# A change to a kernel

A Trainium2 kernel in raw Bass. Each change is traced through the code before it is run; then its result is given, and at the end why.

## The inputs

From the reference program:

~~~python
D_MODEL = 1024
BATCH = 1
SEQ = 1024
DEPTH = 1
DEC_BATCH = 8
DEC_SEQ = 8
PAST_LEN = 1024
PAGE_SIZE = 128
DIL_GROUPS = ((128, 1), (512, 4), (2048, 16))
N_GROUPS = 3
N_SLOTS = 8
HEAD_DIM = 64
ATT_W = N_GROUPS * N_SLOTS * HEAD_DIM
ATT_OUT = N_SLOTS * HEAD_DIM
ROPE_THETA = 10000.0
BAND_BLOCK = 128
D_CONV = D_MODEL
CONV_WIDTH = 3
PEER_HEADS = 8
PEER_N_KEYS = 128
PEER_N_EXPERTS = PEER_N_KEYS * PEER_N_KEYS
PEER_D_KEY = 256
PEER_TOPK = 16
PEER_CHUNK = 128
LN_EPS = 1e-5
DEEPNORM_ALPHA = (2.0 * DEPTH) ** 0.25
DEEPNORM_BETA = (8.0 * DEPTH) ** -0.25
N_IN = 3 * ATT_W + 3 * D_CONV + 2 * D_MODEL
NEG_INF = -1e30
kernel_name = "dilated_conv_peer_hybrid_step"
~~~

The reference program's inputs, by name, type and shape:

~~~text
x_prompt: float32 [1, 1024, 1024]
x_sample: float32 [8, 8, 1024]
cache_kv_w128: float32 [1, 8, 128, 2, 8, 64]
cache_kv_w512: float32 [1, 8, 512, 2, 8, 64]
cache_kv_w2048: float32 [1, 8, 1024, 2, 8, 64]
state_conv: float32 [1, 8, 2, 1024]
w_in: float32 [1, 1024, 9728]
conv_w: float32 [1, 3, 1024]
w_branch_attn: float32 [1, 512, 1024]
w_branch_conv: float32 [1, 1024, 1024]
w_out: float32 [1, 1024, 1024]
ln1_g: float32 [1, 1024]
ln1_b: float32 [1, 1024]
peer_w_q: float32 [1, 1024, 2048]
peer_keys_1: float32 [1, 128, 128]
peer_keys_2: float32 [1, 128, 128]
peer_u: float32 [1, 16384, 1024]
peer_v: float32 [1, 16384, 1024]
ln2_g: float32 [1, 1024]
ln2_b: float32 [1, 1024]
~~~

## The kernel

This version passes the check below. Parts that the changes do not touch are left out, as marked.

~~~python
import math
from contextlib import ExitStack
import numpy as np
import concourse.bass as bass
from concourse import mybir
from concourse.alu_op_type import AluOpType as ALU
ACT = mybir.ActivationFunctionType
F32 = mybir.dt.float32
F32R = mybir.dt.float32r
BF16 = mybir.dt.bfloat16
U32 = mybir.dt.uint32
AX = mybir.AxisListType
P = 128
D = 1024
KD = D // P
SEQ = 1024
DB, DS = 8, 8
# ... lines 18 to 20 left out
PT = SEQ // P
SLOTS, HD, NG = 8, 64, 3
AW = SLOTS * HD
ATT_W = NG * AW
SP = SLOTS // 2
# ... lines 26 to 30 left out
SCALE = HD ** -0.5
HEADS, KEYS, TOPK = 8, 128, 16
NEG = -1e30
LOW = -3.0e38
C_CONV = 3 * ATT_W
GTILES = 4
# ... lines 37 to 49 left out
def load_x(nc, io, k):
    with ExitStack() as c:
        xin = c.enter_context(nc.sbuf_tensor("xin", [P, 2, D], F32))
        ps = c.enter_context(nc.psum_tensor("x_ps", [P, 2, D], F32))
        x_in = [nc.alloc_semaphore(f"x_in{b}") for b in range(2)]
        x_turned, x_hi, x_lo = (nc.alloc_semaphore(n) for n in ("x_turned", "x_hi", "x_lo"))
        consts = nc.alloc_semaphore("consts_in")
# ... lines 57 to 93 left out
def prompt_attn(nc, io, k):
# ... lines 95 to 104 left out
    SR = 3
# ... lines 106 to 119 left out
    with ExitStack() as c:
        def sb(n, s, d=F32):
            return c.enter_context(nc.sbuf_tensor(n, s, d))
        def sem(n):
            return nc.alloc_semaphore(n)
# ... lines 125 to 127 left out
        mask = sb("mask", [P, 8 * P])
# ... lines 129 to 134 left out
        part, fac = sb("den_part", [P, 2, 2, PT, 2]), sb("fac", [P, 2, PT, 2])
        with nc.sbuf_tensor("w_parts_k", [P, 2, KD, W3], F32R) as w2:
            pass
        S = sb("S", [P, SR, 512])
        PTs = sb("PTs", [P, 2, 512])
        O = sb("O_kept", [P, 2, PT, P])
        attS = sb("attS", [P, SEQ])
        ps = c.enter_context(nc.psum_tensor("a_ps", [P, 8, 512], F32))
# ... lines 143 to 149 left out
        s_ready, s_free = sem("s_ready"), sem("s_free")
        p_ready = sem("p_ready")
        pt_ready, pt_done = sem("pt_ready"), sem("pt_done")
# ... lines 153 to 158 left out
        consts = sem("a_consts")
# ... lines 160 to 169 left out
        def _(sp):
            sp.dma_start(cos[:], io["c_cos"].rearrange("p (t c) -> p t c", t=NT)).then_inc(consts, 16)
            sp.dma_start(sin[:], io["c_sin"].rearrange("p (t a c) -> p t a c", t=NT, a=2)).then_inc(consts, 16)
            sp.dma_start(mask[:], io["c_mask_prompt"]).then_inc(consts, 16)
            def load(s, ri):
                for f in range(2):
                    if s * 3 + ri >= 1:
                        sp.wait_ge(w_lo_done, (s * 3 + ri - 1) * 2 + f + 1)
                    for kk in range(4):
                        sp.dma_start(raw[:, f, kk].rearrange("p (g c) -> p g c", g=NG),
                                     w_view[ORDER[ri], s, f, kk]).then_inc(raw_in[f], 16)
            def keep_rows(s, which, buf):
                for g in range(NG):
                    first = (SEQ - min(GROUPS[g][0], SEQ)) // P
                    cols = slice(g * P, (g + 1) * P)
                    dst = kv_prompt[g][0, 0, :, which].rearrange("(t p) (s j) e -> s p t (j e)", p=P, j=2)[s]
                    sp.dma_start(dst, buf[:, first:PT, cols]).then_inc(kv_out, 16)
                    dst = kv_sample[g][0, :, PREV[g] - DS:, which].rearrange("b r (s j) e -> s b r (j e)", j=2)[s]
                    sp.dma_start(dst, buf[:NS, PT, cols]).then_inc(kv_out, 16)
            load(0, 0)
            for s in range(SP):
# ... lines 191 to 208 left out
                def flat(x):
# ... lines 210 to 212 left out
                sp.wait_ge(p_ready, s * NU + NN)
                sp.dma_start(nat[0], flat(mine[:, 0])).then_inc(stat_out[0], 16)
                sp.wait_ge(stat_out[0], 16 * (s + 1))
                sp.dma_start(classes(other[:, 1]), by_class[0]).then_inc(stat_in[0], 16)
                sp.wait_ge(p_ready, s * NU + NU)
                sp.dma_start(by_class[1], classes(mine[:, 1])).then_inc(stat_out[1], 16)
                sp.wait_ge(stat_out[1], 16 * (s + 1))
                sp.dma_start(flat(other[:, 0]), nat[1]).then_inc(stat_in[1], 16)
# ... lines 221 to 233 left out
        def _(act):
            def split_w(s, ri):
                for f in range(2):
                    act.wait_ge(raw_in[f], (s * 3 + ri + 1) * 64)
                    act.activation(parts(ri)[:, 0, 4 * f:4 * f + 4], raw[:, f], ACT.Copy).then_inc(w_hi_done, 1)
            def copy_turn(s, ri, t):
                at = (s * 2 + ri - 1) * PT + t
                dst = (kT, qT)[ri - 1]
                src = ps[:, 3 + t % 2, :W3].rearrange("p (g n) -> p g n", g=NG)
                act.wait_ge(turned, at + 1)
# ... lines 244 to 247 left out
                act.activation(dst[:, 1:].rearrange("p g (c j) -> p g c j", c=NC)[:, :, :, t * J:(t + 1) * J],
                               src[:, 1:].rearrange("p g (j c) -> p g c j", c=NC), ACT.Copy).then_inc(turn_free, 1)
            def exp(s, u):
                kind, where, h = units[u]
                n = len(key_blocks(u)) * P
                st = mine[:, 0, where, h] if kind == "N" else mine[:, 1, r_tile(where), h]
                act.wait_ge(s_free, s * NU + u + 1)
                act.activation(S[:, u % SR, :n], S[:, u % SR, :n], ACT.Exp, bias=st[:, 0:1], scale=-1.0,
                               accum_out=st[:, 1:2]).then_inc(p_ready, 1)
            def copy_probs(s, u):
                n = len(key_blocks(u)) * P
                act.wait_ge(pt_ready, s * NU + u + 1)
                if u >= 2:
                    act.wait_ge(o_ready, s * NU + u - 1)
                act.activation(PTs[:, u % 2, :n], ps[:, 5 + u % 2, :n], ACT.Copy).then_inc(pt_done, 1)
            def weigh_groups(s):
                act.wait_ge(shifted, s + 1)
                act.activation(shift[:], shift[:], ACT.Exp).then_inc(exped, 1)
            def turned_out(s):
                if s >= 1:
                    act.wait_ge(att_out, 16 * s)
                for b in range(2):
                    act.wait_ge(at_ready, 2 * s + b + 1)
                    act.activation(attS[:, b * 512:(b + 1) * 512], ps[:, 3 + b], ACT.Copy).then_inc(at_done, 1)
# ... lines 272 to 293 left out
        def _(dve):
            dve.wait_ge(consts, 48)
# ... lines 296 to 300 left out
            def keep(s, t):
                n = rows_of(t)
                dve.wait_ge(z_ready, z_of(s, 0, t) + 1)
                dve.tensor_copy(vR[:n, t], ps[:n, z_of(s, 0, t) % 3, :W3]).then_inc(z_free, 1)
            def rotate(s, ri, t):
# ... lines 306 to 318 left out
                dve.tensor_tensor(out, out, t4, ALU.add).then_inc(rot_done, 1)
            def mask_scores(s, u):
                kind, where, h = units[u]
                at, n = mask_at(u)
                st = mine[:, 0, where, h] if kind == "N" else mine[:, 1, r_tile(where), h]
                dve.wait_ge(s_ready, s * NU + u + 1)
                if u >= SR:
                    dve.wait_ge(pt_ready, s * NU + u - SR + 1)
                dve.tensor_tensor_reduce(S[:, u % SR, :n], ps[:, u % SR, :n], mask[:, at:at + n], -SCALE, -LOW,
                                         ALU.add, ALU.min, st[:, 0:1]).then_inc(s_free, 1)
            def keep_out(s, u):
# ... lines 330 to 332 left out
                dve.tensor_copy(dst[:, h * HD:(h + 1) * HD], ps[:, OBANK[u % 3], :HD]).then_inc(o_kept, 1)
            def combine(s):
# ... lines 335 to 351 left out
                dve.tensor_tensor(o4, o4, fac[:].rearrange("p w i h -> p (w i h)").unsqueeze(2).to_broadcast([P, 4 * PT, HD]),
                                  ALU.mult).then_inc(scaled, 1)
# ... lines 354 to 384 left out
        def _(pe):
# ... lines 386 to 393 left out
            def turn(s, ri, t):
                at = (s * 2 + ri - 1) * PT + t
                src = kR[:, t] if ri == 1 else qR[:, t % 2]
                pe.wait_ge(rot_done, (s * 2 + ri - 1) * NT + t + 1)
                if at >= 2:
                    pe.wait_ge(turn_free, at - 1)
                for g in range(NG):
                    m = pe.transpose(ps[:, 3 + t % 2, g * P:(g + 1) * P], src[:, g * P:(g + 1) * P], k["ident"][:])
                m.then_inc(turned, 1)
            def scores(s, u):
# ... lines 404 to 410 left out
                for g in ((0,) if kind == "N" else (1, 2)):
                    tiles = [j for gg, j in key_blocks(u) if gg == g]
                    n = len(tiles) * P
                    m = pe.matmul(ps[:, u % SR, off:off + n], qT[h * HD:(h + 1) * HD, g, q * P:(q + 1) * P],
                                  kT[h * HD:(h + 1) * HD, g, tiles[0] * P:tiles[0] * P + n], start=True, stop=True)
                    off += n
                m.then_inc(s_ready, 1)
            def turn_probs(s, u):
                pe.wait_ge(p_ready, s * NU + u + 1)
                if u >= 2:
                    pe.wait_ge(pt_done, s * NU + u - 1)
                for x in range(len(key_blocks(u))):
                    m = pe.transpose(ps[:, 5 + u % 2, x * P:(x + 1) * P], S[:, u % SR, x * P:(x + 1) * P], k["ident"][:])
                m.then_inc(pt_ready, 1)
            def weigh_values(s, u):
                h = units[u][2]
                blocks = key_blocks(u)
                pe.wait_ge(pt_done, s * NU + u + 1)
                if u >= 3:
                    pe.wait_ge(o_kept, s * NU + u - 2)
                if u == 1:
                    pe.wait_ge(turn_free, (s + 1) * 2 * PT)
                for x, (g, j) in enumerate(blocks):
                    v = vR[:, j, h * HD:(h + 1) * HD] if g == 0 else vP[:, j, (g - 1) * P + h * HD:(g - 1) * P + (h + 1) * HD]
                    m = pe.matmul(ps[:, OBANK[u % 3], :HD], PTs[:, u % 2, x * P:(x + 1) * P], v,
                                  start=(x == 0), stop=(x == len(blocks) - 1))
                m.then_inc(o_ready, 1)
            def join(s):
                pe.wait_ge(scaled, s + 1)
                for b in range(2):
                    for i in range(PT // 2):
                        pe.matmul(ps[:, 3 + b, i * P:(i + 1) * P], O[:, 0, b * PT // 2 + i], k["ident"][:],
                                  start=(i == 0), stop=False)
                    for cl in range(NC):
                        m = pe.matmul(ps[:, 3 + b].rearrange("p (j c) -> p c j", c=NC)[:, cl], O[:, 1, r_tile((cl, b))],
                                      k["ident"][:], start=False, stop=(cl == NC - 1))
                    m.then_inc(at_ready, 1)
            for s in range(SP):
                if s >= 1:
                    pe.wait_ge(s_free, s * NU)
                for ri in range(3):
                    pe.wait_ge(w_lo_done, (s * 3 + ri) * 2 + 2)
                    for t in range(NT):
# ... lines 454 to 456 left out
                        if ri == 1 and t == 0 and s >= 1:
                            pe.wait_ge(at_done, 2 * s)
                        if ri >= 1 and t >= 1:
                            turn(s, ri, t - 1)
                pe.wait_ge(z_free, z_of(s, 2, NT - 1) + 1)
                scores(s, 0)
                scores(s, 1)
                for u in range(NU):
                    if u + 2 < NU:
                        scores(s, u + 2)
                    if units[u][0] == "R" and units[u - 1][0] == "N":
                        pe.wait_ge(vp_in, 16 * (s + 1))
                    turn_probs(s, u)
                    if u >= 1:
                        weigh_values(s, u - 1)
                weigh_values(s, NU - 1)
            join(SP - 1)
def sample_attn(nc, io, k):
    CT = 9
    NEW = NG * DS
    W = CT * P + NEW
    COL = [0] + [P + NEW + P * j for j in range(CT - 1)]
    R = SLOTS * DS
    with ExitStack() as c:
        def sb(n, s, d=F32):
# ... lines 482 to 538 stand in the diff
            load_keys(2)
            for b in range(3, DB):
# ... lines 541 to 703 stand in the diff
    NST = 2 * DB
    CS = NST + 3
    AJ, DJ = 3 * NC, 2 * NC
    with ExitStack() as c:
        def sb(n, s, d=F32):
            return c.enter_context(nc.sbuf_tensor(n, s, d))
        def sem(n):
            return nc.alloc_semaphore(n)
        raw = sb("c_raw", [P, 2, KD, P])
        wh, wl = sb("c_wh", [P, 2, KD, P], F32R), sb("c_wl", [P, 2, KD, P], F32R)
        rows, cs, csj = sb("cs_rows", [CS, D]), sb("cs", [P, KD, CS]), sb("csj", [P, CS])
        ci, z = sb("ci", [P, T]), sb("z", [P, T])
        up, us = sb("u_prompt", [P, 2 + SEQ]), sb("u_sample", [P, DB, 2 + DS])
        gate = sb("gate", [P, 2, T])
        ulast, urows = sb("ulast", [P, KD, 2 + NST]), sb("urows", [2 + NST, D])
        ps = c.enter_context(nc.psum_tensor("c_ps", [P, 8, 512], F32))
        raw_in = [sem(f"c_raw_in{b}") for b in range(2)]
        w_hi, w_lo = sem("c_w_hi"), sem("c_w_lo")
        z_ready = sem("c_z_ready")
        z_act, z_dve = sem("z_act"), sem("z_dve")
        gate_out = [sem(f"gate_out{x}") for x in range(2)]
        gate_free = sem("gate_free")
        rows_in, cs_ready, cs_done = sem("rows_in"), sem("cs_ready"), sem("cs_done")
        last_ready, last_done, last_out = sem("last_ready"), sem("last_done"), sem("last_out")
# ... lines 728 to 731 left out
        def _(sp):
            sp.dma_start(rows[:NST], io["state_conv"][0].rearrange("b t d -> (b t) d")).then_inc(rows_in, 16)
            sp.dma_start(rows[NST:], io["conv_w"][0]).then_inc(rows_in, 16)
            with sp.Fori(0, KD // 2) as q:
# ... lines 736 to 743 left out
        def _(pool):
            pool.sem_inc(gate_free, 2)
            with pool.Fori(0, KD) as j:
# ... lines 747 to 749 left out
                for x in range(2):
                    pool.wait_ge(gate_out[x], (j + 1) * 16)
                    pool.sem_inc(gate_free, 1)
        @block.scalar
        def _(act):
            act.sem_inc(z_act, AJ)
            act.wait_ge(cs_ready, 1)
            act.activation(cs[:], ps[:, 7, :KD * CS].rearrange("p (j s) -> p j s", j=KD), ACT.Copy).then_inc(cs_done, 1)
            with act.Fori(0, KD // 2) as q:
                def split(i):
                    act.wait_ge(raw_in[i % 2], (q * NU + (i // 2 + 1)) * 16)
                    act.wait_ge(z_ready, q * (2 * NU * NC) + (NC * i + NC))
                    act.activation(wh[:, i % 2], raw[:, i % 2], ACT.Copy).then_inc(w_hi, 1)
                split(0)
                for i in range(2 * NU):
# ... lines 765 to 771 left out
                    for x, (a, w) in enumerate(CHUNKS):
                        act.wait_ge(z_ready, q * (2 * NU * NC) + (NC * i + x + 1 + 2 * NC))
                        src = ps[:, (i % 2) * NC + x, :w]
                        if m == 0:
                            act.activation(ci[:, a:a + w], src, ACT.Copy).then_inc(z_act, 1)
# ... lines 777 to 779 left out
            for x in range(2):
                act.activation(urows[:, x * 512:(x + 1) * 512], ps[:2 + NST, 6 + x], ACT.Copy).then_inc(last_done, 1)
        @block.vector
        def _(dve):
            dve.sem_inc(w_lo, 2)
            dve.memset(up[:, 0:2], 0.0)
            dve.wait_ge(cs_done, 1)
            with dve.Fori(0, KD // 2) as q:
# ... lines 788 to 791 left out
                for i in range(2 * NU):
# ... lines 793 to 824 left out
                    if m == 2:
                        for x, (a, w) in enumerate(CHUNKS):
                            dve.wait_ge(z_ready, q * (2 * NU * NC) + (NC * i + x + 1 + 2 * NC))
                            dve.tensor_tensor(z[:, a:a + w], ps[:, (i % 2) * NC + x, :w], z[:, a:a + w],
                                              ALU.mult).then_inc(z_dve, 1)
# ... lines 830 to 832 left out
                        dve.tensor_tensor(k["cvl"][:, bass.ds(j, 1)], z[:].unsqueeze(1),
                                          k["cvh"][:, bass.ds(j, 1)].bitcast(F32), ALU.subtract).then_inc(j_done, 1)
                        dve.drain()
        @block.tensor
        def _(pe):
            pe.sem_inc(z_ready, 2 * NC)
# ... lines 839 to 860 left out
def branches(nc, io, k):
    KW = SP + KD
    NC = len(CHUNKS)
    with ExitStack() as c:
        def sb(n, s, d=F32):
            return c.enter_context(nc.sbuf_tensor(n, s, d))
        def sem(n):
            return nc.alloc_semaphore(n)
# ... lines 869 to 874 left out
        ps = c.enter_context(nc.psum_tensor("r_ps", [P, 8, 512], F32))
# ... lines 876 to 902 left out
        def _(act):
            act.sem_inc(mg_free, 2)
            act.wait_ge(att_in, 16 * SP)
            for s in range(SP):
                act.activation(atth[:, s], gate[:, s // 2, s % 2], ACT.Copy).then_inc(att_hi, 1)
            def split(j, x):
                act.wait_ge(raw_in, (j + 1) * 32)
                act.wait_ge(br_ready, j * NC + NC)
                act.activation(wh[:, x], raw[:], ACT.Copy).then_inc(w_hi, 1)
            split(0, 0)
            with act.Fori(0, (KD - 2) // 2) as q:
                for x in range(2):
# ... lines 915 to 918 left out
                    act.sem_inc(mg_free, 1)
# ... lines 920 to 925 left out
        def _(dve):
            dve.sem_inc(w_lo, 1)
            dve.sem_inc(br_done, 2 * NC)
# ... lines 929 to 935 left out
            def merge(j, x, turn):
                dve.wait_ge(gate_in[x], (turn + 1) * 16)
                dve.wait_ge(mg_free, j + 1)
                for y, (a, w) in enumerate(CHUNKS):
# ... lines 940 to 943 left out
                    dve.tensor_tensor(mg[:, x, a:a + w], mg[:, x, a:a + w], tc[:, y, :w], ALU.add).then_inc(br_done, 1)
# ... lines 945 to 953 left out
        def _(pe):
            pe.sem_inc(br_ready, 2 * NC)
# ... lines 956 to 972 left out
class Norm:
    def __init__(self, nc, c, name, gain, bias):
        def sb(n, s):
            return c.enter_context(nc.sbuf_tensor(f"{name}_{n}", s, F32))
        def sem(n):
            return nc.alloc_semaphore(f"{name}_{n}")
        self.gain_src, self.bias_src = gain, bias
        self.res, self.y = sb("res", [P, 2, D]), sb("y", [P, 2, D])
        self.gain, self.bias, self.eps = sb("gain", [P, D]), sb("bias", [P, D]), sb("eps", [P, 1])
        self.st, self.mv = sb("st", [P, 2, 12]), sb("mv", [P, 2, 2])
        self.std, self.rstd = sb("std", [P, 2]), sb("rstd", [P, 2])
        self.consts, self.eps_ready = sem("consts"), sem("eps_ready")
# ... lines 985 to 987 left out
    def load(self, sp):
        sp.dma_start(self.gain[:], self.gain_src.to_broadcast([P, D])).then_inc(self.consts, 16)
        sp.dma_start(self.bias[:], self.bias_src.to_broadcast([P, D])).then_inc(self.consts, 16)
    def start(self, dve):
        dve.sem_inc(self.summed, 2)
        dve.memset(self.eps[:], EPS).then_inc(self.eps_ready, 1)
    def stats(self, dve, x, n, update):
        y = self.y[:n, x]
        dve.scalar_tensor_tensor(out=y, in0=self.res[:n, x], scalar=ALPHA, in1=update, op0=ALU.mult,
                                 op1=ALU.add).then_inc(self.summed, 1)
# ... lines 998 to 1001 left out
        dve.bn_aggr(self.mv[:n, x], self.st[:n, x]).then_inc(self.var_ready, 1)
    def root(self, act, t, x, n):
        act.wait_ge(self.var_ready, t + 1)
        act.activation(self.std[:n, x:x + 1], self.mv[:n, x, 1:2], ACT.Sqrt, bias=self.eps[:n]).then_inc(self.std_ready, 1)
    def scale(self, dve, t, x, n):
# ... lines 1007 to 1009 left out
        dve.tensor_scalar(self.y[:n, x], self.y[:n, x], self.mv[:n, x, 0:1], self.rstd[:n, x:x + 1],
                          ALU.subtract, ALU.mult).then_inc(self.scaled, 1)
# ... lines 1012 to 1016 left out
def mix_ln1(nc, io, k):
    WB = 4
    with ExitStack() as c:
        def sb(n, s, d=F32):
            return c.enter_context(nc.sbuf_tensor(n, s, d))
        def sem(n):
            return nc.alloc_semaphore(n)
        N = Norm(nc, c, "n1", io["ln1_g"], io["ln1_b"])
# ... lines 1025 to 1028 left out
        ps = c.enter_context(nc.psum_tensor("m_ps", [P, 2, 2, D], F32))
# ... lines 1030 to 1047 left out
        def _(sp):
            def step(t, x, n):
                sp.wait_ge(m_lo, t + 1)
                sp.dma_start(raw[:, x, :, :n], merged[:, :, bass.ds(t * P, n)]).then_inc(tile_in[x], 16)
                sp.wait_ge(N.summed, t + 1)
                sp.dma_start(N.res[:n, x], xrows(t, n)).then_inc(tile_in[x], 16)
                if isinstance(t, int) and t == 0:
                    for kk in range(KD):
                        if kk >= WB:
                            sp.wait_ge(w_lo, kk - WB + 1)
                        sp.dma_start(wraw[:, kk % WB], io["w_out"][0, kk * P:(kk + 1) * P]).then_inc(wraw_in[kk % WB], 16)
                    N.load(sp)
            over_tiles(sp, step)
        @block.scalar
        def _(act):
# ... lines 1063 to 1075 left out
            def step(t, x, n):
                split_next(split, t, x)
                if not isinstance(t, int) or t:
                    turned(t - 1, 1 - x, P)
                N.root(act, t, x, n)
# ... lines 1081 to 1083 left out
        def _(dve):
# ... lines 1085 to 1100 left out
            def step(t, x, n):
                split_next(split, t, x)
                if not isinstance(t, int) or t:
                    turned(t - 1, 1 - x, P)
                dve.wait_ge(h_stored, t + 1)
                dve.wait_ge(y_ready, t + 3)
                N.stats(dve, x, n, ps[:n, 0, x])
                N.scale(dve, t, x, n)
# ... lines 1109 to 1111 left out
        def _(pool):
            pool.sem_inc(h_stored, 2)
            pool.wait_ge(N.consts, 32)
            def step(t, x, n):
                N.affine(pool, t, x, n)
                pool.wait_ge(N.ready, t + 1)
                pool.dma_start(io["s_h"][bass.ds(t * P, n)], N.y[:n, x]).then_inc(h_out[x], 16)
                pool.wait_ge(h_out[x], (t - x) * 8 + 16)
                pool.sem_inc(h_stored, 1)
            over_tiles(pool, step)
        @block.tensor
        def _(pe):
            pe.sem_inc(y_ready, 2)
            def turn(t, x, n):
                pe.wait_ge(N.ready, t + 1)
                pe.wait_ge(ht_lo, t + 1)
                for j in range(KD):
                    m = pe.transpose(ps[:, 1, x, j * P:j * P + n], N.y[:n, x, j * P:(j + 1) * P], k["ident"][:n, :n])
                m.then_inc(h_turned, 1)
            def step(t, x, n):
                pe.wait_ge(m_lo, t + 3)
                pe.wait_ge(N.summed, t + 1)
                for a in range(2):
                    for kk in range(KD):
                        if isinstance(t, int) and t == a == 0:
                            pe.wait_ge(w_lo, kk + 1)
                        m = split3(pe, ps[:n, 0, x, a * 512:(a + 1) * 512], mh[:, x, kk, :n], ml[:, x, kk, :n],
                                   wh[:, kk, a * 512:(a + 1) * 512], wl[:, kk, a * 512:(a + 1) * 512],
                                   kk == 0, kk == KD - 1)
                m.then_inc(y_ready, 1)
                if not isinstance(t, int) or t:
                    turn(t - 1, 1 - x, P)
            over_tiles(pe, step)
            turn(NT - 1, (NT - 1) % 2, NS)
def retrieve(nc, io, k):
    K = TOPK
    NC = len(HCHUNKS)
    NU = 2 * HEADS
    with ExitStack() as c:
        def sb(n, s, d=F32):
            return c.enter_context(nc.sbuf_tensor(n, s, d))
        def sem(n):
            return nc.alloc_semaphore(n)
# ... lines 1155 to 1160 left out
        s1 = sb("scores", [P, 2, 2, NT, P])
# ... lines 1162 to 1172 left out
        count, one, tick = sb("count16", [P, K]), sb("one", [P, 1]), sb("q_tick", [P, 1])
        sel = k["sel"]
        ps = c.enter_context(nc.psum_tensor("q_ps", [P, 8, 512], F32))
        consts = sem("q_consts")
# ... lines 1177 to 1181 left out
        s_ready = sem("q_s_ready")
# ... lines 1183 to 1213 left out
        def _(act):
# ... lines 1215 to 1231 left out
            def scores(h, p):
                act.wait_ge(topped, h + 1)
                for x in range(2):
                    act.wait_ge(s_ready, h * 2 + (x + 3))
                    act.activation(s1[:, p, x, :PT], ps[:, 3:5].rearrange("p b (t n) -> p (b t) n", n=P), ACT.Copy)
                    act.activation(s1[:NS, p, x, PT], ps[:NS, 5, :P], ACT.Copy).then_inc(s_copied, 1)
            def exp(h, p):
                act.wait_ge(e_ready, h + 1)
                act.activation(ex[:, p], ex[:, p], ACT.Exp).then_inc(e_done, 1)
# ... lines 1241 to 1383 left out
def build_gates(nc, io, k):
# ... lines 1385 to 1387 left out
    NGR = GB // GT
    RB = 4
    with ExitStack() as c:
        def sb(n, s, d=F32):
            return c.enter_context(nc.sbuf_tensor(n, s, d))
        def sem(n):
            return nc.alloc_semaphore(n)
# ... lines 1395 to 1400 left out
        ps = c.enter_context(nc.psum_tensor("g_ps", [P, 8, 512], F32))
# ... lines 1402 to 1419 left out
        def _(act):
# ... lines 1421 to 1432 left out
            def copy(i):
                b, at = divmod(i, NGR)
# ... lines 1435 to 1483 left out
def experts(nc, io, k):
    NQ = KEYS // 4
    NPAIR = KEYS // 2
    NB = TB // GB
    CW = TB // 2
    CS = 6
# ... lines 1490 to 1494 left out
    with ExitStack() as c:
        def sb(n, s, d=F32):
            return c.enter_context(nc.sbuf_tensor(n, s, d))
        def sem(n):
            return nc.alloc_semaphore(n)
# ... lines 1500 to 1511 left out
        ps = c.enter_context(nc.psum_tensor("e_ps", [P, 8, 512], F32))
# ... lines 1513 to 1531 left out
        def _(sp):
# ... lines 1533 to 1566 left out
            for q in range(-1, NQ):
# ... lines 1568 to 1576 left out
                t, at = divmod(q + 2, NQ // GTILES)
# ... lines 1578 to 1660 left out
        def _(dve):
# ... lines 1662 to 1672 left out
            def coefs(e):
# ... lines 1674 to 1678 left out
                dve.tensor_tensor(t3, t3, gate[:, p % 2, :, w], ALU.mult).then_inc(c_full, 1)
# ... lines 1680 to 1682 left out
            def add(q, d):
                n = q * KD + d
                out = acc[:, d].rearrange("p (y n) -> p y n", y=2)
                new = ps[:, 4 + 2 * (n % 2):6 + 2 * (n % 2), :CW]
                dve.wait_ge(o_ready, n + 1)
                if q == 0:
                    dve.tensor_copy(out, new).then_inc(o_added, 1)
                else:
                    dve.tensor_tensor(out, new, out, ALU.add).then_inc(o_added, 1)
# ... lines 1692 to 1700 left out
            def weigh(s, x):
# ... lines 1702 to 1708 left out
                if r % P == 0:
                    if t >= 1:
                        dve.wait_ge(f_out, 16 * t)
                    dve.tensor_scalar(f, vrow[:, r % RING], coef[:, s % 2, x:x + 1], None, ALU.mult).then_inc(weighed, 1)
                else:
                    dve.scalar_tensor_tensor(out=f, in0=vrow[:, r % RING], scalar=coef[:, s % 2, x:x + 1], in1=f,
                                             op0=ALU.mult, op1=ALU.add).then_inc(weighed, 1)
            def weights(s):
                dve.wait_ge(row_gelu, s + 1)
                dve.tensor_tensor(coef[:, s % 2], gelud[:, s % 2], gsel[:, s * HB:(s + 1) * HB],
                                  ALU.mult).then_inc(row_coef, 1)
# ... lines 1720 to 1759 left out
        def _(pe):
            def activations(e):
# ... lines 1762 to 1764 left out
                for y in range(2):
                    for kk in range(KD):
                        cols = slice(kk * P, (kk + 1) * P)
# ... lines 1768 to 1771 left out
            def values(q, d):
# ... lines 1773 to 1778 left out
                for y in range(2):
                    for b in range(4):
                        s, cols = (4 * q + b) % CS, slice(y * CW, (y + 1) * CW)
# ... lines 1782 to 1793 left out
def ln2_out(nc, io, k):
    with ExitStack() as c:
        def sem(n):
            return nc.alloc_semaphore(n)
        N = Norm(nc, c, "n2", io["ln2_g"], io["ln2_b"])
        stage = c.enter_context(nc.sbuf_tensor("f_stage", [P, 2, KD, P], F32))
        frow = c.enter_context(nc.sbuf_tensor("f_in_row", [P, 2, D], F32))
        ps = c.enter_context(nc.psum_tensor("f_ps", [P, 2, D], F32))
# ... lines 1802 to 1819 left out
        def _(act):
            act.wait_ge(N.eps_ready, 1)
            def step(t, x, n):
                if t >= GTILES:
                    if t >= GTILES + 2:
                        act.wait_ge(f_ready, t - GTILES - 1)
                    act.activation(stage[:, x, :, :n], k["acc"][:, :, t * P - TA:t * P - TA + n], ACT.Copy).then_inc(staged, 1)
                N.root(act, t, x, n)
            over_tiles(act, step)
        @block.vector
        def _(dve):
            N.start(dve)
            def step(t, x, n):
                dve.wait_ge(y_stored, t + 1)
                dve.wait_ge(h_in[x], 16 * loaded(t))
                if t >= GTILES:
                    dve.wait_ge(f_ready, t - GTILES + 1)
                N.stats(dve, x, n, ps[:n, x] if t >= GTILES else frow[:n, x])
                N.scale(dve, t, x, n)
            over_tiles(dve, step)
        @block.gpsimd
        def _(pool):
            pool.sem_inc(y_stored, 2)
            pool.wait_ge(N.consts, 32)
            def step(t, x, n):
                N.affine(pool, t, x, n)
                pool.wait_ge(N.ready, t + 1)
                dst = io["o_y_prompt"][0].rearrange("(t p) d -> t p d", p=P)[t] if n == P else \
                    io["o_y_sample"].rearrange("b s d -> (b s) d")
                pool.dma_start(dst, N.y[:n, x]).then_inc(y_out[x], 16)
                pool.wait_ge(y_out[x], 16 * (t // 2 + 1))
                pool.sem_inc(y_stored, 1)
# ... lines 1852 to 1861 left out
def program(nc, io, phases=99):
    def scratch(name, shape):
        io[name] = nc.dram_tensor(name, shape, F32).ap()
# ... lines 1865 to 1873 left out
    with ExitStack() as c:
        k = {"ident": c.enter_context(nc.sbuf_tensor("ident", [P, P], F32)),
             "cache_moved": c.enter_context(nc.semaphore("cache_moved"))}
        done = 0
# ... lines 1878 to 1915 left out
_INS = ["x_prompt", "x_sample", "cache_kv_w128", "cache_kv_w512", "cache_kv_w2048", "state_conv", "w_in", "conv_w",
        "w_branch_attn", "w_branch_conv", "w_out", "ln1_g", "ln1_b", "peer_w_q", "peer_keys_1", "peer_keys_2",
        "peer_u", "peer_v", "ln2_g", "ln2_b"]
_OUTS = [("o_y_prompt", (1, SEQ, D)), ("o_y_sample", (DB, DS, D)),
         ("o_kv0_prompt", (1, 1, 128, 2, SLOTS, HD)), ("o_kv1_prompt", (1, 1, 512, 2, SLOTS, HD)),
         ("o_kv2_prompt", (1, 1, 1024, 2, SLOTS, HD)), ("o_conv_prompt", (1, 1, 2, D)),
         ("o_kv0_sample", (1, DB, 128, 2, SLOTS, HD)), ("o_kv1_sample", (1, DB, 512, 2, SLOTS, HD)),
         ("o_kv2_sample", (1, DB, 1024, 2, SLOTS, HD)), ("o_conv_sample", (1, DB, 2, D))]
def shape_constants():
    pos = np.arange(NT * P).astype(np.float32)
    pos[SEQ:T] = SEQ + np.arange(NS) % DS
# ... lines 1927 to 1930 left out
    cos = cos.reshape(NT, P, 32).transpose(1, 0, 2)
    sin = np.stack([-sin, sin], 1).reshape(NT, P, 2, 32).transpose(1, 0, 2, 3)
# ... lines 1933 to 1937 left out
    mask = np.concatenate([visible(q - a + d * P, 0) for d in (1, 0)] + [visible(4 * (q - a), g) for g in (1, 2)] +
                          [visible(4 * (q - a + d * P), g) for g in (1, 2) for d in (1, 0)], 1)
    t = np.arange(AW // HD * DS)[:, None] % DS
    cols = []
    for g, n in enumerate(PREV):
        r = np.arange(n)[None, :]
        if g == 2:
            r = r[:, (r[0] % 16) < DS]
        cols.append(visible(n + t - r, g))
    new = [visible(t - np.arange(DS)[None, :], g) for g in range(NG)]
    smask = np.concatenate([cols[0], *new, cols[1], cols[2]], 1)
    return {"c_ident": np.eye(P, dtype=np.float32),
            "c_cos": np.ascontiguousarray(cos.reshape(P, -1)), "c_sin": np.ascontiguousarray(sin.reshape(P, -1)),
            "c_mask_prompt": np.where(mask, 0.0, NEG).astype(np.float32),
            "c_mask_sample": np.where(smask, 0.0, NEG).astype(np.float32),
            "c_count": np.tile(np.arange(P, dtype=np.float32), (P, 1))}
def kernel(**inputs):
    import numpy as _np
    import concourse.bacc as _bacc
    from concourse import mybir as _mybir
    from concourse.bass_utils import run_bass_kernel_spmd as _run
    nc = _bacc.Bacc("TRN2", target_bir_lowering=False, num_devices=1)
    arrays, io = {}, {}
    for name in _INS:
        a = _np.ascontiguousarray(inputs[name])
        arrays[f"in_{name}_dram"] = a
        io[name] = nc.dram_tensor(f"in_{name}_dram", a.shape, _mybir.dt.from_np(a.dtype), kind="ExternalInput").ap()
# ... lines 1965 to 1971 stand in the diff
        io[name] = nc.dram_tensor(f"out_{name}_dram", shape, _mybir.dt.float32, kind="ExternalOutput").ap()
    program(nc, io)
    r = _run(nc, [arrays], core_ids=[0])
    return tuple(r.results[0][f"out_{name}_dram"] for name, _ in _OUTS)
~~~

## The check

Each version is built for the chip and then run in the instruction-level simulator with its race detector on. The run must end, and the outputs must be finite and agree with the reference within bounds. A version can fail by a data race, a semaphore race, a deadlock, NaN or inf, wrong values, a read of memory that it has not written, or a refusal by the build. The simulator fills memory that was never written with NaN and refuses most reads of bytes that still belong to an earlier tile.

## Change 1, to the kernel above

~~~diff
--- before.py
+++ after.py
@@ -482,57 +482,45 @@
             return c.enter_context(nc.sbuf_tensor(n, s, d))
         def sem(n):
             return nc.alloc_semaphore(n)
-        C = sb("cache", [P, 2, CT, 2 * AW])
+        V = sb("cache_v", [P, 2, CT, AW])
         new = sb("new", [NEW, 2, 3, AW])
-        KT = sb("KT", [P, SP, W])
+        KT = sb("KT", [P, 2, SP, W])
         QB = sb("QB", [P, NG, SP * 80])
-        S = sb("Ss", [R, W])
+        S = sb("Ss", [R, 2, W])
         mask = sb("smask", [R, W])
         PTs = sb("PTss", [P, CT + 1, R])
         mx, nm, den, rden = sb("mx", [R, 1]), sb("snm", [R, 1]), sb("sden", [R, 1]), sb("srden", [R, 1])
-        tick = sb("stick", [P, 1])
         O = sb("O", [2 * DS, 2, AW])
         att = sb("att_new", [P, SP, NS])
-        OT = 5 * R
         ps = c.enter_context(nc.psum_tensor("b_ps", [P, 8, 512], F32))
         S0 = 3 * 512 + 512 - P - NEW
         flat = ps.rearrange("p b n -> p (b n)")
         keys_in = [sem(f"keys_in{b}") for b in range(2)]
         values_in = [sem(f"values_in{b}") for b in range(2)]
-        pv_done = sem("pv_done")
         st_ready, st_done = sem("st_ready"), sem("st_done")
-        kt_ready = [sem("ktA_ready"), sem("ktD_ready")]
-        kt_done = [sem("ktA_done"), sem("ktD_done")]
         s_ready, sm_ready, p_exp, p_ready = sem("ss_ready"), sem("ssm_ready"), sem("sp_exp"), sem("sp_ready")
         pt_ready, pt_act, pt_dve = sem("spt_ready"), sem("spt_act"), sem("spt_dve")
-        o_copied, last_turned = sem("so_copied"), sem("so_last_turned")
-        o_done = sem("so_done")
-        out_sem, consts = sem("b_out"), sem("b_consts")
+        pv_done, o_copied, o_turned, o_done = sem("pv_done"), sem("so_copied"), sem("so_turned"), sem("so_done")
+        out_sem, consts, q_zero = sem("b_out"), sem("b_consts"), sem("b_q_zero")
         block = c.enter_context(nc.Block())
-        NA, ND = (CT + 1) // 2, CT // 2
-        caches = [io["cache_kv_w128"], io["cache_kv_w512"], io["cache_kv_w2048"]]
-        rows = [x[0].rearrange("b r w s e -> b r (w s e)") for x in caches]
         @block.sync
         def _(sp):
+            def load_keys(b):
+                x = b % 2
+                if b >= 2:
+                    sp.wait_ge(s_ready, b - 1)
+                for w in range(2):
+                    sp.dma_start(new[:, x, w], io["s_qkv"][w, :, b]).then_inc(keys_in[x], 16)
+                sp.dma_start(KT[:, x, :, :P], io["cache_kT"][b][:, :, :P]).then_inc(keys_in[x], 16)
+                sp.dma_start(KT[:, x, :, P + NEW:], io["cache_kT"][b][:, :, P:]).then_inc(keys_in[x], 16)
+            def load_values(b):
+                x = b % 2
+                if b >= 2:
+                    sp.wait_ge(pv_done, b - 1)
+                sp.dma_start(new[:, x, 2], io["s_qkv"][2, :, b]).then_inc(values_in[x], 16)
+                sp.dma_start(V[:, x], io["cache_vS"][b]).then_inc(values_in[x], 16)
+            load_keys(0)
             sp.dma_start(mask[:], io["c_mask_sample"]).then_inc(consts, 16)
-            def load(b, part, done, ws):
-                x, cols = b % 2, slice(part * AW, (part + 1) * AW)
-                sp.dma_start(C[:, x, 0, cols], rows[0][b][:, cols]).then_inc(done[x], 16)
-                sp.dma_start(C[:, x, 1:5, cols], rows[1][b].rearrange("(t p) e -> p t e", p=P)[:, :, cols]).then_inc(done[x], 16)
-                far = rows[2][b].rearrange("(m a r) e -> m a r e", m=4, r=16)[:, :, :DS, cols]
-                for m in range(4):
-                    sp.dma_start(C[:, x, 5 + m, cols], far[m]).then_inc(done[x], 16)
-                for w in ws:
-                    sp.dma_start(new[:, x, w], io["s_qkv"][w, :, b]).then_inc(done[x], 16)
-            def load_keys(b):
-                if b >= 2:
-                    sp.wait_ge(kt_ready[0], (b - 1) * NA)
-                load(b, 0, keys_in, (0, 1))
-            def load_values(b):
-                if b >= 2:
-                    sp.wait_ge(pv_done, b + 1)
-                load(b, 1, values_in, (2,))
-            load_keys(0)
             load_keys(1)
             load_values(0)
             load_values(1)
@@ -541,163 +529,152 @@
                 load_keys(b)
                 load_values(b - 1)
             load_values(DB - 1)
-            sp.wait_ge(o_done, DB + 1)
+            sp.wait_ge(o_done, DB)
             sp.dma_start(io["s_att"].rearrange("s p n -> p s n")[:, :, SEQ:], att[:]).then_inc(out_sem, 16)
             sp.wait_ge(out_sem, 16)
         @block.gpsimd
         def _(pool):
-            pool.memset(QB[:], 0.0).then_inc(consts, 1)
-        def over_sequences(eng, step):
-            step(0, 0, True)
-            with eng.Fori(0, (DB - 2) // 2) as q:
-                step(q * 2 + 1, 1, True)
-                step(q * 2 + 2, 0, True)
-            step(DB - 1, 1, False)
+            pool.memset(QB[:], 0.0).then_inc(q_zero, 1)
         @block.scalar
         def _(act):
-            act.sem_inc(kt_done[0], 1)
-            def copy_queries(b, x):
+            def copy_queries(b):
+                x = b % 2
                 act.wait_ge(st_ready, b + 1)
-                st = ps[:, 2, :2 * SP * NEW].rearrange("p (w s n) -> p w s n", w=2, s=SP)
-                act.activation(KT[:, :, P:P + NEW], st[:, 1], ACT.Copy)
+                st = ps[:, x, :2 * SP * NEW].rearrange("p (w s n) -> p w s n", w=2, s=SP)
                 for h in range(2):
                     rng = slice(h * HD, (h + 1) * HD)
-                    m = act.activation(
+                    act.activation(
                         QB[rng].rearrange("p g (s w) -> p s g w", w=80)[:, :, :, h * DS:(h + 1) * DS],
                         st[rng, 0].rearrange("p s (g t) -> p s g t", g=NG), ACT.Copy)
-                m.then_inc(st_done, 1)
-            def copy_keys(b, x, js):
-                for j in js:
-                    act.wait_ge(kt_ready[0], b * NA + (j // 2 + 1))
-                    act.activation(KT[:, :, COL[j]:COL[j] + P], ps[:, 0].rearrange("p (s n) -> p s n", s=SP),
-                                   ACT.Copy).then_inc(kt_done[0], 1)
-            def step(b, x, more):
-                if more:
-                    copy_keys(b + 1, 1 - x, [0])
-                    copy_queries(b + 1, 1 - x)
-                    copy_keys(b + 1, 1 - x, [2])
+                act.activation(KT[:, x, :, P:P + NEW], st[:, 1], ACT.Copy).then_inc(st_done, 1)
+            def exp(b):
                 act.wait_ge(sm_ready, b + 1)
-                act.activation(S[:], S[:], ACT.Exp, bias=nm[:], accum_out=den[:]).then_inc(p_exp, 1)
-                if more:
-                    copy_keys(b + 1, 1 - x, range(4, CT, 2))
+                act.activation(S[:, b % 2], S[:, b % 2], ACT.Exp, bias=nm[:], accum_out=den[:]).then_inc(p_exp, 1)
+            def copy_probs(b):
                 act.wait_ge(pt_ready, b + 1)
                 act.activation(PTs[:, 0:5], ps[:, 6, :5 * R].rearrange("p (j r) -> p j r", j=5),
                                ACT.Copy).then_inc(pt_act, 1)
-            act.wait_ge(consts, 17)
-            copy_keys(0, 0, [0])
-            copy_queries(0, 0)
-            copy_keys(0, 0, range(2, CT, 2))
-            over_sequences(act, step)
+            act.wait_ge(q_zero, 1)
+            copy_queries(0)
+            copy_queries(1)
+            exp(0)
+            for b in range(1, DB):
+                copy_probs(b - 1)
+                if b + 1 < DB:
+                    copy_queries(b + 1)
+                exp(b)
+            copy_probs(DB - 1)
         @block.vector
         def _(dve):
-            dve.sem_inc(kt_done[1], 1)
-            dve.sem_inc(o_done, 1)
-            dve.sem_inc(o_copied, 1)
-            dve.wait_ge(consts, 17)
-            def copy_keys(b, x, js):
-                for j in js:
-                    dve.wait_ge(kt_ready[1], b * ND + (j // 2 + 1))
-                    dve.tensor_copy(KT[:, :, COL[j]:COL[j] + P],
-                                    ps[:, 1].rearrange("p (s n) -> p s n", s=SP)).then_inc(kt_done[1], 1)
-            def step(b, x, more):
+            def mask_scores(b):
                 dve.wait_ge(s_ready, b + 1)
-                dve.memset(tick[:], 0.0)
-                dve.tensor_tensor_reduce(S[:], flat[:R, S0:S0 + W], mask[:], SCALE, LOW, ALU.add, ALU.max, mx[:])
+                dve.tensor_tensor_reduce(S[:, b % 2], flat[:R, S0:S0 + W], mask[:], SCALE, LOW, ALU.add, ALU.max, mx[:])
                 dve.drain()
                 dve.tensor_scalar(nm[:], mx[:], -1.0, None, ALU.mult).then_inc(sm_ready, 1)
-                if more:
-                    copy_keys(b + 1, 1 - x, [1, 3])
+            def divide(b):
                 dve.wait_ge(p_exp, b + 1)
                 dve.reciprocal(rden[:], den[:])
                 dve.drain()
-                dve.tensor_scalar(S[:], S[:], rden[:], None, ALU.mult).then_inc(p_ready, 1)
-                if more:
-                    copy_keys(b + 1, 1 - x, range(5, CT, 2))
+                dve.tensor_scalar(S[:, b % 2], S[:, b % 2], rden[:], None, ALU.mult).then_inc(p_ready, 1)
+            def copy_probs(b):
                 dve.wait_ge(pt_ready, b + 1)
                 dve.tensor_copy(PTs[:, 5:CT], ps[:, 7, :4 * R].rearrange("p (j r) -> p j r", j=4))
                 dve.tensor_copy(PTs[:NEW, CT], ps[:NEW, 7, 4 * R:5 * R]).then_inc(pt_dve, 1)
-                if not isinstance(b, int) or b:
-                    keep(b - 1)
-                dve.wait_ge(pv_done, b + 3)
-                dve.tensor_copy(O[:, x], ps[:2 * DS, 2]).then_inc(o_copied, 1)
+            def copy_out(b):
+                dve.wait_ge(pv_done, b + 1)
+                dve.tensor_copy(O[:, b % 2], ps[:2 * DS, 2]).then_inc(o_copied, 1)
             def keep(b):
+                dve.wait_ge(o_turned, b + 1)
                 for h in range(2):
                     rng = slice(h * HD, (h + 1) * HD)
-                    o = ps[rng, 7, OT:].rearrange("p (s n) -> p s n", n=2 * DS)[:, :SP, h * DS:(h + 1) * DS]
-                    m = dve.tensor_copy(att[rng, :, bass.ds(b * DS, DS)], o)
+                    o = ps[rng, 1, 256:].rearrange("p (s n) -> p s n", n=2 * DS)[:, :SP, h * DS:(h + 1) * DS]
+                    m = dve.tensor_copy(att[rng, :, b * DS:(b + 1) * DS], o)
                 m.then_inc(o_done, 1)
-            copy_keys(0, 0, range(1, CT, 2))
-            over_sequences(dve, step)
-            dve.wait_ge(last_turned, 1)
+            dve.wait_ge(consts, 16)
+            mask_scores(0)
+            divide(0)
+            for b in range(1, DB):
+                if b >= 2:
+                    copy_out(b - 2)
+                mask_scores(b)
+                copy_probs(b - 1)
+                if b >= 2:
+                    keep(b - 2)
+                divide(b)
+            copy_out(DB - 2)
+            copy_probs(DB - 1)
+            keep(DB - 2)
+            copy_out(DB - 1)
             keep(DB - 1)
         @block.tensor
         def _(pe):
-            pe.sem_inc(pv_done, 2)
             ident = k["ident"]
-            pe.wait_ge(consts, 17)
-            def turn_keys(b, x, j):
-                pe.wait_ge(kt_done[j % 2], b * (NA, ND)[j % 2] + (j // 2 + 1))
-                for s in range(SP):
-                    m = pe.transpose(ps[:, j % 2, s * P:(s + 1) * P], C[:, x, j, s * P:(s + 1) * P], ident[:])
-                m.then_inc(kt_ready[j % 2], 1)
-            def turn(b, x):
-                pe.wait_ge(keys_in[x], (b - x) * 64 + 128)
-                if not isinstance(b, int) or b:
-                    pe.wait_ge(o_copied, b)
-                turn_keys(b, x, 0)
+            def turn(b):
+                x = b % 2
+                pe.wait_ge(keys_in[x], 64 * (b // 2 + 1))
                 for w in range(2):
                     for s in range(SP):
                         at = (w * SP + s) * NEW
-                        m = pe.transpose(ps[:, 2, at:at + NEW], new[:, x, w, s * P:(s + 1) * P], ident[:NEW, :NEW])
+                        m = pe.transpose(ps[:, x, at:at + NEW], new[:, x, w, s * P:(s + 1) * P], ident[:NEW, :NEW])
                 m.then_inc(st_ready, 1)
-                for j in range(1, CT):
-                    turn_keys(b, x, j)
-            def scores(b, x):
+            def scores(b):
                 pe.wait_ge(st_done, b + 1)
-                pe.wait_ge(kt_done[0], b * NA + (NA + 1))
-                pe.wait_ge(kt_done[1], b * ND + (ND + 1))
+                if b >= 1:
+                    pe.wait_ge(sm_ready, b)
                 pieces = [(0, 0, P)] + [(g, P + g * DS, DS) for g in range(NG)] + [(1, COL[1], 512), (2, COL[5], 512)]
                 for g, at, w in pieces:
                     for s in range(SP):
                         m = pe.matmul(flat[:R, S0 + at:S0 + at + w], QB[:, g, s * 64:(s + 1) * 64],
-                                      KT[:, s, at:at + w], start=(s == 0), stop=(s == SP - 1))
+                                      KT[:, b % 2, s, at:at + w], start=(s == 0), stop=(s == SP - 1))
                 m.then_inc(s_ready, 1)
-            def turn_out(b, x):
-                pe.wait_ge(o_copied, b + 2)
-                pe.wait_ge(o_done, b + 1)
-                for s in range(SP):
-                    m = pe.matmul(ps[:, 7, OT + s * 2 * DS:OT + (s + 1) * 2 * DS], O[:, x, s * P:(s + 1) * P],
-                                  ident[:2 * DS, :2 * DS], start=True, stop=True)
-                return m
-            def weigh_values(b, x, more):
-                if not isinstance(b, int) or b:
-                    turn_out(b - 1, 1 - x)
+            def turn_probs(b):
+                x = b % 2
                 pe.wait_ge(p_ready, b + 1)
-                pe.matmul(ps[:, 6, :R], S[:, :P], ident[:R, :R], start=True, stop=True)
+                if b >= 1:
+                    pe.wait_ge(pt_act, b)
+                    pe.wait_ge(pt_dve, b)
+                pe.matmul(ps[:, 6, :R], S[:, x, :P], ident[:R, :R], start=True, stop=True)
                 for j in range(1, CT):
-                    pe.transpose(ps[:, 6 + j // 5, (j % 5) * R:(j % 5 + 1) * R], S[:, COL[j]:COL[j] + P], ident[:R, :R])
-                pe.transpose(ps[:NEW, 7, 4 * R:5 * R], S[:, P:P + NEW], ident[:R, :R]).then_inc(pt_ready, 1)
-                if more:
-                    pe.wait_ge(st_done, b + 2)
+                    pe.transpose(ps[:, 6 + j // 5, (j % 5) * R:(j % 5 + 1) * R], S[:, x, COL[j]:COL[j] + P], ident[:R, :R])
+                pe.transpose(ps[:NEW, 7, 4 * R:5 * R], S[:, x, P:P + NEW], ident[:R, :R]).then_inc(pt_ready, 1)
+            def weigh_values(b):
+                x = b % 2
                 pe.wait_ge(pt_act, b + 1)
                 pe.wait_ge(pt_dve, b + 1)
-                pe.wait_ge(values_in[x], (b - x) * 56 + 112)
+                pe.wait_ge(values_in[x], 32 * (b // 2 + 1))
+                if b >= 1:
+                    pe.wait_ge(o_copied, b)
                 for s in range(SP):
                     out = ps[:2 * DS, 2, s * P:(s + 1) * P]
                     rows = slice(s * 2 * DS, (s + 1) * 2 * DS)
-                    cols = slice(AW + s * P, AW + (s + 1) * P)
+                    cols = slice(s * P, (s + 1) * P)
                     for j in range(CT):
-                        pe.matmul(out, PTs[:, j, rows], C[:, x, j, cols], start=(j == 0), stop=False)
-                    m = pe.matmul(out, PTs[:NEW, CT, rows], new[:, x, 2, s * P:(s + 1) * P], start=False, stop=True)
+                        pe.matmul(out, PTs[:, j, rows], V[:, x, j, cols], start=(j == 0), stop=False)
+                    m = pe.matmul(out, PTs[:NEW, CT, rows], new[:, x, 2, cols], start=False, stop=True)
                 m.then_inc(pv_done, 1)
-            def step(b, x, more):
-                scores(b, x)
-                if more:
-                    turn(b + 1, 1 - x)
-                weigh_values(b, x, more)
-            turn(0, 0)
-            over_sequences(pe, step)
-            turn_out(DB - 1, 1).then_inc(last_turned, 1)
+            def turn_out(b):
+                pe.wait_ge(o_copied, b + 1)
+                if b >= 1:
+                    pe.wait_ge(o_done, b)
+                for s in range(SP):
+                    m = pe.matmul(ps[:, 1, 256 + s * 2 * DS:256 + (s + 1) * 2 * DS], O[:, b % 2, s * P:(s + 1) * P],
+                                  ident[:2 * DS, :2 * DS], start=True, stop=True)
+                m.then_inc(o_turned, 1)
+            turn(0)
+            scores(0)
+            turn(1)
+            for b in range(1, DB):
+                scores(b)
+                if b >= 2:
+                    turn_out(b - 2)
+                turn_probs(b - 1)
+                if b + 1 < DB:
+                    turn(b + 1)
+                weigh_values(b - 1)
+            turn_out(DB - 2)
+            turn_probs(DB - 1)
+            weigh_values(DB - 1)
+            turn_out(DB - 1)
 def conv_gates(nc, io, k):
     UNITS = (0, 2, 1, 3, 4)
     NU, NC = len(UNITS), len(CHUNKS)
@@ -1965,7 +1942,13 @@
     u_turned = _np.ascontiguousarray(inputs["peer_u"][0].reshape(KEYS, KEYS, KD, P).transpose(1, 3, 2, 0)).reshape(KEYS, P, D)
     v_sliced = _np.ascontiguousarray(inputs["peer_v"][0].reshape(KEYS, KEYS // 4, 4, KD, P).transpose(1, 3, 0, 2, 4))
     v_sliced = v_sliced.reshape(KEYS // 4, KD, KEYS, 4 * P)
-    for name, a in (*shape_constants().items(), ("peer_uT", u_turned), ("peer_vQ", v_sliced)):
+    near, mid, far = (_np.asarray(inputs[f"cache_kv_w{n}"])[0] for n in (128, 512, 2048))
+    far = far.reshape(DB, 4, 16, 16, 2, SLOTS, HD)[:, :, :, :DS].reshape(DB, 512, 2, SLOTS, HD)
+    kept = _np.concatenate([near, mid, far], 1)
+    k_turned = _np.ascontiguousarray(kept[:, :, 0].reshape(DB, -1, SP, P).transpose(0, 3, 2, 1))
+    v_tiled = _np.ascontiguousarray(kept[:, :, 1].reshape(DB, -1, P, AW).transpose(0, 2, 1, 3))
+    for name, a in (*shape_constants().items(), ("peer_uT", u_turned), ("peer_vQ", v_sliced), ("cache_kT", k_turned),
+                    ("cache_vS", v_tiled)):
         arrays[f"in_{name}_dram"] = a
         io[name] = nc.dram_tensor(f"in_{name}_dram", a.shape, _mybir.dt.from_np(a.dtype), kind="ExternalInput").ap()
     for name, shape in _OUTS:
~~~

### Trace

1. Hunks in order.
- Buffers: `C` becomes `V` [P,2,9,512]; `KT` gains a parity dimension, as does `S`; `tick` and `OT` go.
- Semaphores: `kt_ready`, `kt_done` and `last_turned` go; `o_turned` and `q_zero` come; the initial increments of `pv_done`, `o_done` and `o_copied` go.
- Sync: `load_keys` brings `new[:, x, 0:2]` and two slices of `cache_kT`; `load_values` brings `new[:, x, 2]` and `cache_vS`.
- Scalar: `copy_queries` reads PSUM bank `x` instead of bank 2; `exp` and `copy_probs` follow in an unrolled order.
- Vector: `mask_scores`, `divide`, `copy_probs`, `copy_out`, `keep`; `keep` reads bank 1 from column 256 instead of bank 7.
- Tensor: `turn` writes bank `x`; `turn_out` writes bank 1 columns 256 to 319; scores stay in banks 3 to 5, probabilities in 6 and 7, values in bank 2.
- Host: `near`, `mid`, `far` are concatenated, and two new inputs are made.

2. Space. The cache buffer shrinks from 73728 to 36864 bytes per partition. `KT` grows from 18816 to 37632 and `S` from 4704 to 9408. The net is a reduction of 13344 bytes, so space closes.

3. Host layout. The removed code split the far rows with m=4, r=16 into 128-partition tiles after keeping 8 of 16, so there are 1024 rows; `reshape(DB, 4, 16, 16, 2, SLOTS, HD)` matches. `kept` has 128+512+512 = 1152 rows. `k_turned` is [8,128,4,1152]. Its slices of 128 and 1024 columns fit `KT[:, x, :, :P]` and `KT[:, x, :, P + NEW:]`, since 1176-152 = 1024. `v_tiled` is [8,128,9,512], equal to `V[:, x]`. Row order equals the mask order `cols[0], new, cols[1], cols[2]`. Values close.

4. DMA counts. Keys use four DMAs, 64 per load; `64 * (b // 2 + 1)` gives 64 for b=0,1 and 128 for b=2,3. Values use two, 32 per load, matching. Can load b+2 mix with load b on one semaphore? `load_keys(2)` waits `s_ready` 1, and `scores(0)` follows `turn(0)`, which waited for the full 64. `load_values(2)` waits `pv_done` 1, which follows `values_in[0]` at 32. No mixing occurs. The `KT` overwrite is ordered by the same `s_ready` wait.

5. `QB` is single-buffered. Does `copy_queries(b+1)` overwrite it under `scores(b)`? It waits `st_ready` b+2, set by the last transpose of `turn(b+1)`, issued after `scores(b)`. The Trainium skill's tensor engine page says matmuls complete in program order, so the reads are finished. The zero fill reaches the scalar engine by `q_zero` and the tensor engine through `st_done`. `S0` is 1896, so the score pieces sit at bank 3 columns 360 to 511, bank 4 and bank 5, none crossing a bank.

6. Small buffers. Before `mask_scores(b)` rewrites `nm`, `divide(b-1)` has waited for `p_exp` b, so `exp(b-1)` is finished. `exp(b)` rewrites `den` only after `sm_ready` b+1, which comes after `divide(b-1)`. `S` parity b%2 is rewritten after `copy_probs(b-2)` saw `pt_ready`. `PTs` is rewritten after `pt_ready` b, issued behind `weigh_values(b-2)`. Both [R,1] results used as scalars have `drain` after their producer where the reader is the same engine. Score banks are protected by `pe.wait_ge(sm_ready, b)`, bank 2 by `o_copied`, banks 6 and 7 by `pt_act` and `pt_dve`.

7. Deadlock, first trips. The tensor engine runs turn(0), scores(0), turn(1), scores(1), turn_probs(0). The last needs `p_ready` 1, from divide(0), from exp(0), which sits behind copy_queries(1), which needs turn(1): already issued. Middle trip b=4: `turn(5)` needs keys 5, whose load waits `s_ready` 4 from scores(3); the preceding `load_values(3)` waits `pv_done` 2, from weigh_values(1) in trip 3-1. All are reachable. Tail: turn_out(6) needs `o_copied` 7 and `o_done` 6; turn_probs(7) precedes keep(6); turn_out(7) needs `o_copied` 8 and `o_done` 7. `o_done` ends at 8, as the sync engine asks. No cycle.

8. Bank 1 now has two uses: odd `turn` and `copy_queries` in columns 0 to 191, and `turn_out` with `keep` from column 256. Can `turn_out(b-2)` meet a scalar read of bank 1? `scores(b)` before it waited `st_done` b+1, so every issued `copy_queries` is finished. That pair is ordered.

9. Can `keep(b-2)` meet an odd `turn(b+1)`? Take b=2.
- Tensor: scores(2); turn_out(0), giving `o_turned` 1; turn_probs(1), giving `pt_ready` 2; turn(3), which writes `ps[:, 1, at:at + NEW]`.
- Vector: copy_out(0), mask_scores(2), copy_probs(1) after `pt_ready` 2, then keep(0), reading `ps[rng, 1, 256:]`.

The only wait before turn(3)'s transposes is `keys_in[1]` at 128. That load waits `s_ready` 2, from scores(1), and nothing from the vector engine. The tensor engine first waits for keep(0) with `pe.wait_ge(o_done, b)` inside turn_out(1), in trip 3, after turn(3). In the other direction keep(0) waits only for `o_turned` 1. Nothing orders the pair.

10. Are differing columns enough? No. The Trainium skill's PSUM page says a TensorE write and a VectorE read in one bank and quadrant collide even at disjoint columns. turn(3) writes 128 partitions and keep(0) covers both 64-partition halves, so quadrants overlap. Further, copy_queries(3) waits only `st_ready` 4 and reads bank 1 on the scalar engine, also unordered with keep(0); two reads collide too. The same happens at b=4 with turn(5) and keep(2), and b=6 with turn(7) and keep(4). At even b+1 the turn uses bank 0 and no clash exists.

11. The removed layout had `keep` in bank 7, where the next tensor write waited for `o_done`, while queries used bank 2. The move to bank 1 dropped that protection for the odd query turns.

12. Weighing: shapes, counts, values and progress all hold. The missing order is structural and recurs three times. Whether accesses actually overlap depends on key arrival, but a detector that follows semaphore order should report the bank conflict first. The forecast is a data race on PSUM bank 1 between `keep(0)` and `turn(3)` or its scalar copy; the remaining doubt is whether the detector judges by bank or by overlapping bytes.

Verdict before the run: it fails with a data race (chance of passing: 13 in 100).

### Result

The version failed with a data race.

~~~text
PsumBankConflict: PSUM bank conflict (core 0): DVE READ(b_ps) and the earlier PE WRITE(b_ps) both use PSUM bank 1, partitions 0-31, and nothing orders them: the earlier instruction is PE instruction #3904 and engine DVE is only synchronized with PE instructions through #3896.
Prior Instruction I-7824 :  PE Matmult out=[dt.float32@b_ps_set+680:[[4096, 128], [1, 24]]] in=[dt.float32@ident_set:[[128, 24], [1, 24]], dt.float32@new_set+2432:[[3072, 24], [1, 128]]] start_tensor_calc=True stop_tensor_calc=True is_transpose=True tile_size=(32, 128) tile_position=(0, 0)  update:S[st_ready]++1
Current Instruction I-7539 : DVE TensorCopy wait:S[so_turned]>=1 out=[dt.float32@att_new_set:[[256, 64], [64, 4], [1, 8]]] in=[dt.float32@b_ps_set+768:[[4096, 64], [16, 4], [1, 8]]] 
~~~

## Trying a fix

Step 9 found this: the PE write I-7824 (`st_ready`, byte 680 of bank 1) is an odd `turn`, and the DVE read I-7539 (`so_turned`) is `keep`. `turn(b)` must wait for `keep(b-3)`, `o_done` b-2; `copy_queries` then follows through `st_ready`.

~~~diff
--- before.py
+++ after.py
@@ -613,4 +613,6 @@
                 x = b % 2
                 pe.wait_ge(keys_in[x], 64 * (b // 2 + 1))
+                if x == 1 and b >= 3:
+                    pe.wait_ge(o_done, b - 2)
                 for w in range(2):
                     for s in range(SP):
~~~

`turn(3)`, `turn(5)` and `turn(7)` now wait for `o_done` 1, 3 and 5, from `keep(0)`, `keep(2)` and `keep(4)`. Each `keep` needs only `turn_out` and `turn_probs`, issued earlier in the same trip, so no cycle arises. Later `keep` calls follow `st_done` through `scores` and `o_turned`. No count or space changes; the remaining risk is a second fault elsewhere that the early stop hid. Chance of passing: 88 in 100.

The patched version passed the check.

The run confirms the wait: it ends with right values and no conflict reported; it was not run on a chip. The patch cures the fault. It gives up letting an odd query turn run before the `keep` three sequences back. "byte 680 of bank 1" is false: 680 counts float32 elements, so it is column 168. "needs only `turn_out` and `turn_probs`" is false too: `copy_out` and `mask_scores` come first, waiting for `pv_done` and `s_ready`, both issued earlier.

## Why change 1 failed

The deciding rule, from the PSUM page and the message: accesses of two engines to one bank and one quadrant that nothing orders conflict even at disjoint columns. In the passing kernel `keep` read bank 7, where the next `turn_out` waited for `o_done`, while query turns used bank 2, guarded by `o_copied`. On a chip, overlap in time would raise `PSUM_COLLISION` and can return wrong data (not run).

The trace in hindsight. The forecast was right, by the true cause; steps 9 and 10 decided it. False or incomplete details:
- Step 2, "a reduction of 13344 bytes": this is the net of the three tiles listed there; the removed `tick` adds 4, which makes it 13348.
- Step 6, "Both [R,1] results used as scalars": `mx` is the tensor input of `tensor_scalar`; only `rden` is a scalar there.
- Step 9, "The only wait before turn(3)'s transposes" and "nothing from the vector engine": `turn_probs(1)` waits `p_ready` 2, and `scores(1)`, behind `s_ready` 2, waits `sm_ready` 1. Both signals precede `keep(0)`, so the race stands.

The result settles the doubt whether the detector judges by bank. The second pair, `copy_queries(3)` against `keep(0)`, is not in the message; the patched version orders it through `st_ready`, behind the new wait.

To carry over. When a change gives a PSUM bank a new use, list every engine's accesses to that bank by quadrant, whatever the columns, and find what orders each pair of accesses by two different engines in one quadrant, directly or through other waits, in each loop parity.
